# A change to a kernel

A Trainium2 kernel in raw Bass. Each change is traced through the code before it is run; then its result is given, and at the end why.

## The inputs

From the reference program:

~~~python
D_MODEL = 1024
BATCH = 1
SEQ = 512
DEPTH = 2
DEC_BATCH = 1
DEC_SEQ = 1024
PAST_LEN = 128
EPS = 1e-6
N_EVEN = (DEPTH + 1) // 2
N_ODD = DEPTH // 2
W_A = D_MODEL
S5_GROUP = 16
S5_GROUPS = W_A // S5_GROUP
S5_STATE = 64
MLA_HEADS = D_MODEL // 128
MLA_NOPE = 128
MLA_ROPE = 64
MLA_V = 128
W_B = MLA_HEADS * MLA_V
Q_LORA = (3 * D_MODEL) // 8
KV_LORA = D_MODEL // 4
ROPE_THETA = 10000.0
Q_BLOCK = 128
MLA_SCALE = (MLA_NOPE + MLA_ROPE) ** -0.5
W_C = D_MODEL
MLSTM_HEADS = 4
MLSTM_DH = W_C // MLSTM_HEADS
CONV_WIDTH = 3
CONV_PAD = CONV_WIDTH // 2
W_D = D_MODEL
GLA_HEADS = 4
GLA_DK_TOTAL = W_D // 2
GLA_DK = GLA_DK_TOTAL // GLA_HEADS
GLA_DV = W_D // GLA_HEADS
GATE_RANK = 16
GATE_TAU = 16.0
CHUNK = 64
EVEN_SPLITS = (W_A, W_A, Q_LORA, KV_LORA, MLA_ROPE, W_B)
IN_EVEN = sum(EVEN_SPLITS)
ODD_SPLITS = (W_C, W_C, W_C, W_C, 4 * MLSTM_HEADS, GLA_DK_TOTAL, GLA_DK_TOTAL, W_D, W_D, 2 * GATE_RANK)
IN_ODD = sum(ODD_SPLITS)
F32 = jnp.float32
~~~

The reference program's inputs, by name, type and shape:

~~~text
x_prompt: float32 [1, 512, 1024]
x_sample: float32 [1, 1024, 1024]
pre_norm: float32 [2, 1024]
post_norm: float32 [2, 1024]
e_w_in: float32 [1, 1024, 3776]
e_lam_re: float32 [1, 2, 64, 64]
e_lam_im: float32 [1, 2, 64, 64]
e_log_dt: float32 [1, 2, 64]
e_b_re: float32 [1, 2, 64, 64, 16]
e_b_im: float32 [1, 2, 64, 64, 16]
e_c_re: float32 [1, 2, 64, 16, 64]
e_c_im: float32 [1, 2, 64, 16, 64]
e_d_skip: float32 [1, 1024]
e_w_glu: float32 [1, 1024, 1024]
e_q_norm: float32 [1, 384]
e_w_uq: float32 [1, 384, 1536]
e_kv_norm: float32 [1, 256]
e_w_ukv: float32 [1, 256, 2048]
e_w_out: float32 [1, 2048, 1024]
o_w_in: float32 [1, 1024, 7216]
o_conv_w: float32 [1, 3, 1024]
o_conv_b: float32 [1, 1024]
o_w_q: float32 [1, 4, 256, 256]
o_w_k: float32 [1, 4, 256, 256]
o_gate_b: float32 [1, 16]
o_c_norm: float32 [1, 1024]
o_w_gate2: float32 [1, 2, 16, 512]
o_gate2_b: float32 [1, 2, 512]
o_d_norm: float32 [1, 1024]
o_w_out: float32 [1, 2048, 1024]
~~~

## The kernel

This version passes the check below. Parts that the changes do not touch are left out, as marked.

~~~python
from contextlib import ExitStack
import math
import numpy as np
import concourse.bass as bass
from concourse import mybir
F32 = mybir.dt.float32
F32R = mybir.dt.float32r
# ... lines 8 to 13 stand in the diff
LP, LS = 512, 1024
T = LP + LS
NT = T // P
SEQS = ((0, LP), (LP, LS))
EPS = 1e-6
W256 = 256
IN_EVEN = 3776
E_U, E_ZA, E_CQ, E_ZB = 0, 1024, 2048, 2752
QL, KVL, ROPE = 384, 256, 64
CW = QL + KVL + ROPE
HEADS, NOPE, VD = 8, 128, 128
MLA_SCALE = (NOPE + ROPE) ** -0.5
G5, GC, ST = 64, 16, 64
CH = 8
NCS, NCP = LS // CH, LP // CH
IN_ODD = 7216
O_U, O_V, O_O, O_Z, O_G, O_Q, O_K, O_VD, O_ZD, O_LR = 0, 1024, 2048, 3072, 4096, 4112, 4624, 5136, 6160, 7184
MH, MD = 4, 256
GH, GK, GV = 4, 128, 256
def bc(ap, dim, n):
    a = ap.unsqueeze(dim)
    shape = list(a.shape)
    shape[dim] = n
    return a.broadcast_to(shape)
class Stage:
    def __init__(self, nc, tag):
        self.nc, self.tag, self.ctx, self.sems = nc, tag, ExitStack(), []
    def __enter__(self):
        return self
    def __exit__(self, *a):
        self.over()
# ... lines 45 to 56 left out
    def sb(self, name, shape, dt=F32):
        return self.ctx.enter_context(self.nc.sbuf_tensor(f"{self.tag}_{name}", shape, dt))
    def ps(self, name, shape):
        return self.ctx.enter_context(self.nc.psum_tensor(f"{self.tag}_{name}", shape, F32))
    def sem(self, name):
        self.sems.append(self.ctx.enter_context(self.nc.semaphore(f"{self.tag}_{name}")))
        return self.sems[-1]
# ... lines 64 to 115 left out
def even_front(nc, d, after):
    NPAIR = G5 // 2
    Q = 2 * NPAIR
# ... lines 119 to 146 left out
    with Stage(nc, "ef") as s:
        hhi = s.sb("hhi", [P, KT, T], F32R)
        hlo = s.sb("hlo", [P, KT, T], F32R)
# ... lines 150 to 153 left out
        ident = s.sb("ident", [P, P])
# ... lines 155 to 187 left out
        small = area[:, pbase:pbase + 15 * Q].rearrange("p (k q) -> p k q", k=15)
# ... lines 189 to 197 left out
        after.bank = pb
# ... lines 199 to 216 left out
        with s.block() as block:
            @block.sync
            def _(sp):
# ... lines 220 to 266 left out
                sp.dma_start(ident[:, :], d["ident"][:, :]).then_inc(const_in, 16)
# ... lines 268 to 273 left out
                for k, name in enumerate(("lam_re", "lam_im", "log_dt")):
                    sp.dma_start(small[:, k, :].rearrange("p (a b) -> p a b", a=2), d[name]).then_inc(s5_in, 16)
# ... lines 276 to 351 left out
            def _(act):
# ... lines 353 to 451 left out
                act.activation(small[:, 3, :], small[:, 2, :], ACT.Exp).then_inc(sin_out, 1)
                done = catch_up(5, done)
                act.wait_ge(sin_in, 1)
                act.activation(small[:, 6, :], small[:, 4, :], ACT.Exp).then_inc(sin_out, 1)
                done = catch_up(6, done)
                act.wait_ge(sin_in, 2)
                act.activation(small[:, 9, :], small[:, 7, :], ACT.Sin).then_inc(sin_out, 1)
                act.activation(small[:, 10, :], small[:, 8, :], ACT.Sin).then_inc(sin_out, 1)
# ... lines 460 to 496 left out
            def _(dve):
# ... lines 498 to 503 left out
                def mean(i):
                    dve.wait_ge(sq_done, i + 1)
                    dve.tensor_scalar(ss[i % 4][:, 1:2], ss[i % 4][:, 0:1], 1.0 / D, EPS, ALU.mult, ALU.add).then_inc(ms_done, 1)
# ... lines 507 to 530 left out
                def sm(k):
                    return keep[:, :] if k == 15 else small[:, k, :]
                dve.wait_ge(s5_in, 80)
                dve.wait_ge(sin_out, 1)
                link(tt(ident2[:, :], ident[0:2 * GC, 0:GC], ident[0:2 * GC, GC:2 * GC], ALU.add))
# ... lines 536 to 539 left out
                link(dve.tensor_scalar(sm(11), sm(5), 1.0 / TWO_PI, MAGIC, ALU.mult, ALU.add))
                link(dve.tensor_scalar(sm(11), sm(11), MAGIC, None, ALU.subtract))
                for c in (C1, C2, C3):
                    link(dve.scalar_tensor_tensor(sm(5), sm(11), -c, sm(5), ALU.mult, ALU.add))
# ... lines 544 to 546 left out
                link(dve.tensor_scalar(sm(8), sm(8), -1.0, math.pi / 2, ALU.mult, ALU.add))
                dve.sem_inc(sin_in, 1)
                dve.wait_ge(sin_out, 4)
                def cmul(out, a, b, t):
# ... lines 551 to 555 left out
                    link(tt(out[1], t[2], t[3], ALU.add))
# ... lines 557 to 564 left out
                link(tt(pw[0][:, 1:2, :], small[:, 6:7, :], small[:, 10:11, :], ALU.mult))
                link(tt(pw[1][:, 1:2, :], small[:, 6:7, :], small[:, 9:10, :], ALU.mult))
                powers(pw, (1, 2, 4))
                lr, li, nr, ni = sm(0), sm(1), sm(12), pw[1][:, 1, :]
                link(dve.tensor_scalar(nr, pw[0][:, 1, :], 1.0, None, ALU.subtract))
                link(tt(sm(2), lr, lr, ALU.mult))
                link(tt(sm(3), li, li, ALU.mult))
                link(tt(sm(2), sm(2), sm(3), ALU.add))
                link(dve.reciprocal(sm(3), sm(2)))
                for a, x, y, op in ((13, (nr, lr), (ni, li), ALU.add), (14, (ni, lr), (nr, li), ALU.subtract)):
# ... lines 575 to 581 left out
                turn1 = [small[:, k:k + 1, :] for k in (10, 9)]
                un = [small[:, k:k + 1, :] for k in (7, 8)]
# ... lines 584 to 591 left out
                coef = [small[:, k:k + 1, :].broadcast_to([P, CH, Q]) for k in (13, 14)]
# ... lines 593 to 595 left out
                for x, op in ((0, ALU.subtract), (1, ALU.add)):
# ... lines 597 to 603 left out
                def inputs(b):
# ... lines 605 to 617 left out
                    for x, op in ((0, ALU.subtract), (1, ALU.add)):
                        dve.wait_ge(bp_mul, 4 * b + 3 + x)
                        tt(out[x], out[x], tmp[x], op).then_inc(bp_done, 1)
                def outputs(b):
# ... lines 622 to 634 left out
                    for x, op in ((0, ALU.subtract), (1, ALU.add)):
                        dve.wait_ge(cp_mul, 4 * b + 3 + x)
                        tt(out[x], out[x], tmp[x], op).then_inc(cp_done, 1)
                def turns(b):
# ... lines 639 to 641 left out
                    for dr in range(2):
# ... lines 643 to 654 left out
                        for x, op in ((0, ALU.subtract), (1, ALU.add)):
# ... lines 656 to 660 left out
                def rotate(b, j):
# ... lines 662 to 676 left out
                    for x, op in ((0, ALU.add), (1, ALU.subtract)):
# ... lines 678 to 681 left out
                def scan(b):
                    dve.wait_ge(rho_done, 4 * (b + 1))
                    dve.wait_ge(rot_done, 4 * (b + 1))
                    for x in range(2):
                        z = flat(zz[:, x, :, :, :])
                        dve.tensor_tensor_scan(z, flat(rho), z, 0.0, ALU.mult, ALU.add).then_inc(scan_done, 1)
                def lag_rows(b):
# ... lines 689 to 693 left out
                    for j in range(2):
                        dve.scalar_tensor_tensor(mid[:, j, :], ident2[:, :], dsk[:, 4 * b + 2 * j:4 * b + 2 * j + 1], k4[:, j, 0:GC],
                                                 ALU.mult, ALU.add).then_inc(mid_done, 1)
                    dve.wait_ge(mid_done, 2 * (b + 1))
                    tt(rows[:, :, 7, :], mid[:, :, :], k4[:, :, 2 * TC - GC:2 * TC], ALU.add).then_inc(row_done, 1)
# ... lines 699 to 731 left out
            def _(pe):
                def flip(i):
# ... lines 734 to 736 left out
                    for k in range(KT):
                        mm = pe.transpose(tp[i % 2][:, k * P:(k + 1) * P], xt[i % 4][:, k * P:(k + 1) * P], ident[:, :])
# ... lines 739 to 753 left out
                def bt_flip(b):
                    for j in range(2):
# ... lines 756 to 760 left out
                        for x in range(4):
                            mm = pe.transpose(pb[j][:, x * P:(x + 1) * P], bp[:, x // 2, x % 2, j, :], ident[:, :])
# ... lines 763 to 851 left out
def glu(nc, d, start, after):
# ... lines 853 to 857 left out
    with Stage(nc, "gl") as s:
# ... lines 859 to 893 left out
        with s.block() as block:
            @block.sync
            def _(sp):
# ... lines 897 to 923 left out
                for g in range(4, TG):
# ... lines 925 to 935 left out
                    if g == TG - 2:
# ... lines 937 to 941 left out
                        for x in range(2):
                            sp.dma_start(after.pos[:, x, :], d["rope_fm"][x][:, LP:T]).then_inc(after.pos_in, 16)
# ... lines 944 to 1012 left out
            def _(dve):
# ... lines 1014 to 1018 left out
                def normed(i):
                    a = acc[i % 2]
                    for x, n in enumerate((QL, KVL)):
                        dve.wait_ge(ss_mm, 2 * i + x + 1)
                        dve.tensor_scalar(a[:, cut(x)], a[:, cut(x)], 1.0 / n, EPS, ALU.mult, ALU.add).then_inc(ms_done, 1)
# ... lines 1024 to 1088 left out
def attention(nc, d, ahead, start):
# ... lines 1090 to 1133 left out
    with Stage(nc, "at") as s:
        chi, clo = s.sb("chi", [P, KC, T], F32R), s.sb("clo", [P, KC, T], F32R)
# ... lines 1136 to 1138 left out
        assert ahead.bytes <= 4 * (2 * KC * T + 2 * KC * P + 3 * 4 * VD)
        ident = s.sb("ident", [P, P])
        st = [s.sb(f"st{u}", [P, 4]) for u in range(3)]
        qnh, qnl, qr, knh, knl, krh, krl = (s.sb(x, [P, T], F32R) for x in ("qnh", "qnl", "qr", "knh", "knl", "krh", "krl"))
# ... lines 1143 to 1146 left out
        with Stage(nc, "ap") as o_:
            o_.sb("latents", [P, 2, KC, 512])
            kr2 = o_.sb("kr2", [P, 2, T])
# ... lines 1150 to 1153 left out
        qrr = s.sb("qrr", [P, T])
# ... lines 1155 to 1197 left out
        with s.block() as block:
            @block.sync
            def _(sp):
# ... lines 1201 to 1244 left out
                sp.dma_start(ident[:, :], d["ident"][:, :]).then_inc(const_in, 16)
# ... lines 1246 to 1281 left out
            def _(pool):
# ... lines 1283 to 1304 left out
                def query_split(h, long):
                    t = slice(LP, T) if long else slice(0, LP)
# ... lines 1307 to 1423 left out
            def _(dve):
# ... lines 1425 to 1433 left out
                def key_rope(i):
# ... lines 1435 to 1440 left out
                    tt(kr2[:, 0, t], kr2[:, 0, t], kr2[:, 1, t], ALU.add).then_inc(kr_done, 1)
                def query_rope(x):
# ... lines 1443 to 1453 left out
                    tt(r1[u][:, :], r1[u][:, :], r2[u][:, :], ALU.add).then_inc(rope_done, 1)
# ... lines 1455 to 1520 left out
            def _(pe):
# ... lines 1522 to 1587 left out
                def turn(n, g):
# ... lines 1589 to 1591 left out
                    for c in range(4):
                        mm = pe.transpose(ring[slot["t", n, g] % 3][:, c * P:(c + 1) * P], pr[n % 3][:, (4 * g + c) * P:(4 * g + c + 1) * P], ident[:, :])
# ... lines 1594 to 1700 left out
class CellStart:
    G0 = 5
    CHUNK = (1, 2, 0)
    def __init__(self, nc, outer):
        with Stage(nc, "mw") as s:
# ... lines 1706 to 1710 left out
            self.ahi, self.alo = (s.sb(x, [P, 2, T], F32R) for x in ("ahi", "alo"))
# ... lines 1712 to 1718 left out
def out_projection(nc, d, tag, pre, post, segments, even, odd=None):
# ... lines 1720 to 1729 left out
    with Stage(nc, tag) as s:
# ... lines 1731 to 1783 left out
        with s.block() as block:
            @block.sync
            def _(sp):
# ... lines 1787 to 1821 left out
                for m in range(2, total):
                    if m > NT1:
                        tile(m)
                    if odd and m == total - 3:
                        sp.dma_start(hident[:, :], d["ident"][:, :]).then_inc(hc_in, 16)
# ... lines 1827 to 1912 left out
            def _(dve):
                def scale(i):
                    st = hss[i % 2]
                    dve.wait_ge(odd.sq_done, i + 1)
                    dve.tensor_scalar(st[:, 1:2], st[:, 0:1], 1.0 / D, EPS, ALU.mult, ALU.add).then_inc(odd.ms_done, 1)
# ... lines 1918 to 1935 left out
                for x, out, m in segs:
# ... lines 1937 to 1939 left out
                    dve.tensor_scalar(st[:, 1:2], st[:, 0:1], 1.0 / D, EPS, ALU.mult, ALU.add).then_inc(ms_done, 1)
# ... lines 1941 to 1947 left out
                    dve.tensor_tensor(xt[u][:, :], xt[u][:, :], tmp[:, :], ALU.add).then_inc(out_ready, 1)
# ... lines 1949 to 2014 left out
def even_out_projection(nc, d, ahead, odd):
    out_projection(nc, d, "eo", ahead, d["post_norm"][0],
                   ((d["x_prompt"], d["x1"][0:LP, :], 0, LP // P), (d["x_sample"], d["x1"][LP:T, :], LP // P, LS // P)), True, odd)
def odd_front(nc, d, start, cell):
    w = d["o_w_in"].rearrange("(k p) n -> p k n", p=P)
    gw = d["gate_w"].rearrange("(k p) n -> p k n", p=P)
    head = [[("q", h), ("k", h), ("vd", 2 * h), ("vd", 2 * h + 1), ("zd", 2 * h), ("zd", 2 * h + 1)] for h in range(GH)]
# ... lines 2022 to 2024 left out
    home = {"g": "gg", "q": "qkd", "k": "qkd", "zd": "kn", "u": "uc", "o": "za", "z": "zb"}
# ... lines 2026 to 2041 left out
            outs.append(("t", n - 1))
    if turned(NG - 1):
        outs.append(("t", NG - 1))
    place = {x: i for i, x in enumerate(outs)}
    stored = [0] * 4
    landed = {}
    for i, x in enumerate(outs):
        if not (x[0] == "g" and turned(x[1])):
            stored[i % 4] += 1
        landed[x] = (i % 4, 16 * stored[i % 4])
    total_out = list(stored)
    START, SPAN = 18, 29
    TAIL = START + GH * SPAN + 1
    BW = 32
    def slot(n):
        h, r = divmod(n - START, SPAN)
        return (h, r) if 0 <= h < GH else (None, None)
    bwd = [(n, n - 1, n == (t0 + ln) // P - 1) for t0, ln in SEQS for n in range((t0 + ln) // P - 1, t0 // P, -1)]
    fwd = [(n, n + 1, n == t0 // P) for t0, ln in SEQS for n in range(t0 // P, (t0 + ln) // P - 1)]
    steps = [(1,) + x for x in bwd] + [(0,) + x for x in fwd]
    NS = len(steps)
    NBW = len(bwd)
    fstep = {x[1]: m for m, x in enumerate(steps) if x[0] == 0}
    source = {x[2]: m for m, x in enumerate(steps) if x[0] == 0}
    def flips(r):
        if 9 <= r < 9 + NBW // 2:
            return [2 * (r - 9) + a for a in range(2)]
        return [fstep[r - 14]] if r - 14 in fstep else []
    def products(r):
        return flips(r - 1)
    with Stage(nc, "og") as s:
# ... lines 2073 to 2079 stand in the diff
        zg = [s.sb(f"zg{u}", [P, 2, P]) for u in range(2)]
        s.sb("h0lo", [P, 4, KT, P], F32R)
        wraw = s.sb("wraw", [P, KT, P])
        ident, m_f, m_b = (s.sb(n, [P, P]) for n in ("ident", "m_f", "m_b"))
        y = [s.sb(f"y{u}", [P, GV]) for u in range(2)]
        small = s.sb("small", [P, 128])
        s.sb("w0", [P, 2, KT, P], F32R)
        yo = [s.sb(f"yo{u}", [P, 2, P]) for u in range(2)]
        kt = [s.sb(f"kt{u}", [P, P]) for u in range(2)]
        cs = s.sb("cs", [P, MH, 2, NT, 2])
        cw = s.sb("cw", [P, 8, 4])
        s.sb("gap", [P, 32])
        s.sb("wst", [P, 4, 2, 512])
        area = s.sb("area", [P, 5 * T])
        v = s.sb("v", [P, NT, GV])
        sb_ = s.sb("sb", [P, NT, GV])
        h1hi, h1lo, h2hi = (s.sb(n, [P, KT, 4 * P], F32R) for n in ("h1hi", "h1lo", "h2hi"))
# ... lines 2097 to 2109 stand in the diff
        w2hi, w2lo, w3hi, w3lo = (w23[:, a, :, :] for a in range(4))
        whi, wlo = (w0hi, w1hi, w2hi, w3hi), (w0lo, w1lo, w2lo, w3lo)
        q, k_, q1, k1, x = (area[:, i * T:(i + 1) * T] for i in range(5))
        sf = [sb_[:, n, :] for n in (LP // P - 1, NT - 1)]
        def column_of(w_, k, f):
            return w_[:, f // 4, f % 4, :] if buf(k) == 1 else w_[:, f, :]
        def raw_of(k):
            if k in ahead:
                return ahead[k]
            r = wraw[:, :, :]
            return r.rearrange("p (a k) n -> p a k n", a=2) if buf(k) == 1 else r
        vs = [t_[:, 6 * i:6 * i + 6, :].rearrange("p n c -> p (n c)") for t_ in (v, sb_) for i in range(2)]
        g_i, g_f, g_x, g_l, g_c, g_m, g_e, g_one = (t_[0:64, :] for t_ in (q, k_, q1, k1, x, e[:, :], vs[0], vs[1]))
        cu = [area[:, u * 2 * T:(u + 1) * 2 * T].rearrange("p (k t) -> p k t", k=2) for u in range(2)]
        ca = [t_[:, :, :].rearrange("p n c -> p (n c)").rearrange("p (k t) -> p k t", k=2) for t_ in (sb_, v)]
        xt = [area[:, u * D:(u + 1) * D] for u in range(4)]
        hf = [area[:, (4 + u) * D:(5 + u) * D] for u in range(2)]
        sq = area[:, 6 * D:7 * D]
        ring = [s.ps(f"ring{k}", [P, 512]) for k in range(3)]
        pk = s.ps("pk", [P, 1024])
        po = s.ps("po", [P, 1024])
        pa = s.ps("pa", [P, 512])
        cell.bank = [pk[:, 0:512], pk[:, 512:1024], po[:, 0:512], po[:, 512:1024], pa[:, :]]
        tp = [pk, po]
        kb = [pk[:, 0:512], pk[:, 512:1024]]
        ob = [po[:, 0:512], po[:, 512:1024]]
        const_in, mask_in = s.sem("const_in"), s.sem("mask_in")
        x_in, sq_done, ms_done, rt_done, rs_done = start.x_in, start.sq_done, start.ms_done, start.rt_done, start.rs_done
        xn_done, tp_done, hf_done, hi_done, lo_done = start.xn_done, start.tp_done, start.hf_done, start.hi_done, start.lo_done
# ... lines 2139 to 2145 stand in the diff
            s.sem(n) for n in ("kt_mm", "kt_done", "kv_mm", "tv_done", "state_done", "dec_done"))
        a_mm, am_mul, am_done, o_mm, osq_done, oms_done, ort_done, ors_done, y_done, y_mm, yo_done = (
            s.sem(n) for n in ("a_mm", "am_mul", "am_done", "o_mm", "osq_done", "oms_done", "ort_done", "ors_done", "y_done", "y_mm", "yo_done"))
        z_in = [s.sem(f"z_in{u}") for u in range(2)]
        y_out = [s.sem(f"y_out{u}") for u in range(2)]
        gz_done, gin, chain, gate_in, gate_out, gt_mm, col_done, m_out, cs_out = (
            s.sem(n) for n in ("gz_done", "gin", "chain", "gate_in", "gate_out", "gt_mm", "col_done", "m_out", "cs_out"))
        cw_in, tap1, tap2, tap3, a_done = (s.sem(n) for n in ("cw_in", "tap1", "tap2", "tap3", "a_done"))
        cu_in = [s.sem(f"cu_in{u}") for u in range(2)]
        a_out = [s.sem(f"a_out{u}") for u in range(2)]
        def chunks(t):
            return t.rearrange("p (n t) -> p n t", t=P)
        with s.block() as block:
            @block.sync
            def _(sp):
                def x_load(i):
                    if i == NT0:
                        for u in range(2):
                            sp.wait_ge(start.x1_done[u], start.x1_total[u])
                    if i >= NT0 + 4:
                        sp.wait_ge(tp_done, i - 3)
                    sp.dma_start(xt[i % 4], d["x1"][i * P:(i + 1) * P, :]).then_inc(x_in[i % 4], 16)
                def w_load(k):
                    sp.wait_ge(wlo_done, k)
                    kind, i = tiles[k]
                    sp.dma_start(wraw[:, :, :],
                                 w[:, :, column[kind] + i * P:column[kind] + (i + 1) * P]).then_inc(w_in, 16)
                def wait_tile(kind, i):
                    k = tiles.index((kind, i))
                    for c in range(3):
                        n = order.index((k, c))
                        slot_, value = landed[("t", n) if turned(n) else ("g", n)]
                        sp.wait_ge(out_done[slot_], value)
# ... lines 2179 to 2191 stand in the diff
                def head_load(h):
                    wait_tile("q", h)
                    wait_tile("k", h)
                    if h:
                        sp.wait_ge(o_mm, NT * h)
                    else:
                        sp.wait_ge(lo_done, NT)
                        sp.wait_ge(hi_done, NT)
                    sp.dma_start(q, d["qkd"][h * GK:(h + 1) * GK, :]).then_inc(qk_in, 16)
                    sp.dma_start(k_, d["qkd"][(GH + h) * GK:(GH + h + 1) * GK, :]).then_inc(qk_in, 16)
                    for a in range(2):
                        wait_tile("vd", 2 * h + a)
                    sp.dma_start(v[:, :, :], d["tmo"][:, h * GV:(h + 1) * GV].rearrange("(n p) c -> p n c", p=P)).then_inc(v_in, 16)
                def z_load(h, n):
                    g = h * NT + n
                    if n == 0:
                        for a in range(2):
                            wait_tile("zd", 2 * h + a)
                    if g >= 2:
                        sp.wait_ge(yo_done, 2 * (g - 1))
                    sp.dma_start(zg[g % 2][:, :, :], d["kn"][h * GV:(h + 1) * GV, n * P:(n + 1) * P].rearrange("(a p) t -> p a t", p=P)).then_inc(z_in[g % 2], 16)
                def y_store(h, n):
                    g = h * NT + n
                    sp.wait_ge(yo_done, 2 * (g + 1))
                    sp.dma_start(d["yt"][D + h * GV:D + (h + 1) * GV, n * P:(n + 1) * P].rearrange("(a p) t -> p a t", p=P),
                                 yo[g % 2][:, :, :]).then_inc(y_out[g % 2], 16)
                def heads_over():
                    sp.wait_ge(o_mm, NT * GH)
                    sp.wait_ge(qk_done, 4 * GH)
                def gates_load():
                    heads_over()
                    sp.wait_ge(gz_done, 3)
                    for dr in range(2):
                        r = slice(dr * BW, dr * BW + MH)
                        sp.dma_start(g_i[r, :], d["gg"][8 * dr:8 * dr + MH, :]).then_inc(gin, 16)
                        sp.dma_start(g_f[r, :], d["gg"][8 * dr + MH:8 * dr + 2 * MH, :]).then_inc(gin, 16)
# ... lines 2228 to 2256 left out
                sp.dma_start(ident[:, :], d["ident"][:, :]).then_inc(const_in, 16)
# ... lines 2258 to 2264 left out
                for n in range(6, NG):
# ... lines 2266 to 2268 left out
                    h, r = slot(n)
                    if n == START - 6:
                        gate_load(0)
                    if r == 0:
                        head_load(h)
                    if r == 8 and h + 1 < GH:
                        gate_load(h + 1)
                    if r is not None and 14 <= r < 14 + NT:
                        z_load(h, r - 14)
                    if r is not None and 17 <= r < 17 + NT:
                        y_store(h, r - 17)
                    if n == TAIL:
                        gates_load()
                    if n == TAIL + 10:
                        gates_store()
                        conv_load(0)
                        conv_load(1)
                    if n > TAIL + 10 and (n - TAIL - 10) % 5 == 0 and (n - TAIL - 10) // 5 <= MH:
                        h = (n - TAIL - 10) // 5 - 1
                        conv_store(h)
                        if h + 2 < MH:
                            conv_load(h + 2)
                        if h + 1 == MH:
                            cell_load()
                for u in range(2):
                    sp.wait_ge(y_out[u], 16 * GH * NT // 2)
                    sp.wait_ge(a_out[u], 16 * MH // 2)
                sp.wait_ge(cs_out, 16)
            @block.gpsimd
            def _(pool):
# ... lines 2299 to 2305 stand in the diff
                                       hhi[i // 4][:, :, i % 4 * P:(i % 4 + 1) * P].bitcast(F32), ALU.subtract).then_inc(lo_done, 1)
                done = 4
                for n in range(NG):
# ... lines 2309 to 2314 stand in the diff
                        pool.memset(g_i, 0.0).then_inc(gz_done, 1)
                        pool.memset(g_f, 0.0).then_inc(gz_done, 1)
                        pool.memset(gbias[:, :], 0.0).then_inc(gz_done, 1)
                        pool.memset(g_one, 1.0).then_inc(gz_done, 1)
                        pool.memset(g_x, 0.0).then_inc(gz_done, 1)
                        pool.memset(g_c, 0.0).then_inc(gz_done, 1)
                        pool.memset(g_m, 0.0).then_inc(gz_done, 1)
            @block.scalar
            def _(act):
                def w_hi(k):
                    if k in ahead:
                        act.wait_ge(start.w23_in[k], 16)
                    else:
                        act.wait_ge(w_in, 16 * (k - 2))
                    if k >= 4:
                        act.wait_ge(grp_done, last_group[before(k)])
                    act.activation(whi[buf(k)], raw_of(k), ACT.Copy).then_inc(whi_done, 1)
                def square(i):
                    act.wait_ge(x_in[i % 4], 16 * (i // 4 + 1))
                    if i:
                        act.wait_ge(sq_done, i)
                    act.activation(sq, xt[i % 4], ACT.Square, accum_out=ss[i % 4][:, 0:1]).then_inc(sq_done, 1)
                def root(i):
                    act.wait_ge(ms_done, i + 1)
                    act.activation(ss[i % 4][:, 2:3], ss[i % 4][:, 1:2], ACT.Sqrt).then_inc(rt_done, 1)
                def h_hi(i):
                    act.wait_ge(hf_done, 2 * (i + 1))
                    act.activation(hhi[i // 4][:, :, i % 4 * P:(i % 4 + 1) * P], hf[i % 2].rearrange("p (k t) -> p k t", k=KT), ACT.Copy).then_inc(hi_done, 1)
                def store(i):
                    kind, n = outs[i]
                    k, c = order[n]
# ... lines 2346 to 2355 left out
                    row = (GH + j if name == "k" else j) * P
                    act.dma_start(d[home[name]][row:row + P, c * 512:(c + 1) * 512], src[:, :]).then_inc(out_done[i % 4], 16)
                def evac(x):
# ... lines 2359 to 2371 left out
                    act.activation(stage[i % 4][:, :], ring[i % 3][:, :] if i else start.first, func, scale=GK ** -0.5 if name == "q" else 1.0).then_inc(evac_done, 1)
# ... lines 2373 to 2381 left out
                def weights_out(h, i):
                    a, c = divmod(i, 3)
                    act.wait_ge(pre_mm, 6 * h + i + 1)
# ... lines 2385 to 2512 left out
            def _(dve):
                tt = dve.tensor_tensor
                def mean(i):
                    dve.wait_ge(sq_done, i + 1)
                    dve.tensor_scalar(ss[i % 4][:, 1:2], ss[i % 4][:, 0:1], 1.0 / D, EPS, ALU.mult, ALU.add).then_inc(ms_done, 1)
# ... lines 2518 to 2530 left out
                def negatives(h, i):
# ... lines 2532 to 2539 left out
                    dve.tensor_scalar(x[:, c * 512:(c + 1) * 512], kb[i % 2], b2[h % 2][:, a:a + 1], 0.0, ALU.add, ALU.min).then_inc(x_done, 1)
                def cumulate(h, a):
                    dve.wait_ge(l_done, 2 * h + a + 1)
                    dve.wait_ge(x_done, 6 * h + 3 * a + 3)
                    for n in range(NT):
                        t = slice(n * P, (n + 1) * P) if a == 0 else slice((n + 1) * P - 1, n * P - 1 if n else None, -1)
                        dve.tensor_tensor_scan(x[:, t], x[:, t], e[:, t], 0.0, ALU.add, ALU.subtract).then_inc(cb_done, 1)
# ... lines 2547 to 2549 left out
                def weigh(h, a):
                    if a == 0:
                        dve.wait_ge(qk_in, 32 * (h + 1))
# ... lines 2553 to 2557 left out
                def advance(h, m):
# ... lines 2559 to 2566 left out
                        dve.tensor_copy(state[g % 2][:, :], tv[g % 2][:, :]).then_inc(state_done, 1)
                    else:
                        dve.scalar_tensor_tensor(state[g % 2][:, :], state[(g - 1) % 2][:, :], dc[:, a, 0, n:n + 1], tv[g % 2][:, :],
                                                 ALU.mult, ALU.add).then_inc(state_done, 1)
                def mask(h, n):
                    g = h * NT + n
                    u = g % 2
                    dve.wait_ge(a_mm, g + 1)
                    if g >= 2:
                        dve.wait_ge(o_mm, g - 1)
                    tt(am[u][:, 0, :], pa[:, 0:P], m_f[:, :], ALU.mult).then_inc(am_mul, 1)
                    tt(am[u][:, 1, :], pa[:, P:2 * P], m_b[:, :], ALU.mult).then_inc(am_mul, 1)
                    dve.wait_ge(am_mul, 2 * (g + 1))
                    tt(am[u][:, 0, :], am[u][:, 0, :], am[u][:, 1, :], ALU.add).then_inc(am_done, 1)
                def finish(h, n):
                    g = h * NT + n
                    u = g % 2
                    dve.wait_ge(y_mm, g + 1)
                    dve.wait_ge(z_in[u], 16 * (g // 2 + 1))
                    if g >= 2:
                        dve.wait_ge(y_out[u], 16 * (g // 2))
                    for a in range(2):
                        dve.scalar_tensor_tensor(yo[u][:, a, :], ob[u][:, GV + a * P:GV + (a + 1) * P], gain[:, 2 * h + a:2 * h + a + 1],
                                                 zg[u][:, a, :], ALU.mult, ALU.mult).then_inc(yo_done, 1)
                def root_mean(h, n):
                    g = h * NT + n
                    w_ = st[g % 2]
                    dve.wait_ge(osq_done, g + 1)
                    dve.tensor_scalar(w_[:, 1:2], w_[:, 0:1], 1.0 / GV, EPS, ALU.mult, ALU.add).then_inc(oms_done, 1)
                    dve.wait_ge(ort_done, g + 1)
                    dve.reciprocal(w_[:, 3:4], w_[:, 2:3]).then_inc(ors_done, 1)
# ... lines 2598 to 2603 stand in the diff
                for i in range(NT0, NT + 1):
                    if i + 1 < NT:
                        mean(i + 1)
                    if i < NT:
                        scale(i)
                    if i == NT0 + 1:
                        dve.wait_ge(const_in, 32)
# ... lines 2611 to 2619 stand in the diff
                                negatives(h, 3 * a + c)
                            if r % 4 == 1:
                                cumulate(h, a)
                        if r in (3, 7):
                            weigh(h, r // 4)
                        for m in products(r):
                            advance(h, m)
                        if 0 <= i < NT:
                            mask(h, i)
                        if 1 <= i < NT + 1:
                            root_mean(h, i - 1)
                        if 2 <= i < NT + 2:
                            finish(h, i - 2)
                links = [0]
                def link(ins):
                    links[0] += 1
                    ins.then_inc(chain, 1)
                    dve.wait_ge(chain, links[0])
                dve.wait_ge(gz_done, 7)
                dve.wait_ge(gin, 96)
                link(dve.tensor_scalar(g_f, g_f, gbias[:, 1:2], None, ALU.add))
                link(dve.tensor_scalar(g_i, g_i, gbias[:, 0:1], None, ALU.add))
                link(dve.scalar_tensor_tensor(g_l, g_f, -1.0, g_f, ALU.mult, ALU.min))
                dve.sem_inc(gate_in, 1)
                dve.wait_ge(gate_out, 2)
                link(dve.tensor_scalar(g_f, g_f, 0.0, None, ALU.min))
                link(tt(g_f, g_f, g_l, ALU.subtract))
                runs = [(slice(dr * BW, dr * BW + MH), slice(t0, t0 + ln) if dr == 0 else slice(t0 + ln - 1, t0 - 1 if t0 else None, -1))
                        for dr in range(2) for t0, ln in SEQS]
                for r, t in runs:
                    link(dve.tensor_tensor_scan(g_x[r, t], g_one[r, t], g_f[r, t], 0.0, ALU.mult, ALU.add))
# ... lines 2651 to 2654 left out
                link(tt(g_e, g_m, g_x, ALU.add))
# ... lines 2656 to 2661 left out
                for h in range(MH):
# ... lines 2663 to 2668 left out
                    for k in range(2):
                        dve.wait_ge(tap1, 2 * h + k + 1)
                        for t0, ln in SEQS:
                            a, z_ = t0, t0 + ln
                            dve.scalar_tensor_tensor(acc[:, k, a + 1:z_], u_[:, k, a:z_ - 1], cw[:, 2 * h + k, 0:1], acc[:, k, a + 1:z_],
                                                     ALU.mult, ALU.add).then_inc(tap2, 1)
                    for k in range(2):
                        dve.wait_ge(tap2, 4 * h + 2 * k + 2)
                        for t0, ln in SEQS:
                            a, z_ = t0, t0 + ln
                            dve.scalar_tensor_tensor(acc[:, k, a:z_ - 1], u_[:, k, a + 1:z_], cw[:, 2 * h + k, 2:3], acc[:, k, a:z_ - 1],
                                                     ALU.mult, ALU.add).then_inc(tap3, 1)
# ... lines 2681 to 2688 left out
            def _(pe):
                def flip(i):
                    pe.wait_ge(xn_done, i + 1)
                    if i >= NT0 + 2:
                        pe.wait_ge(hf_done, 2 * (i - 1))
                    for k in range(KT):
                        mm = pe.transpose(tp[i % 2][:, k * P:(k + 1) * P], xt[i % 4][:, k * P:(k + 1) * P], ident[:, :])
                    mm.then_inc(tp_done, 1)
                def group(n, part=(0, KT)):
                    k, c = order[n]
                    i = place[("g", n)]
                    if part[0] == 0:
                        pe.wait_ge(wlo_done, k + 1)
                        pe.wait_ge(lo_done, 4 * (c + 1))
                        if i >= 3:
                            pe.wait_ge(evac_done, i - 2)
                    out = ring[i % 3][:, :]
                    for f in range(*part):
                        ah, al = column_of(whi[buf(k)], k, f), column_of(wlo[buf(k)], k, f)
                        bh, bl = (t_[c][:, f, :] if c else t_[0][:, :, f, :] for t_ in (hhi, hlo))
                        pe.matmul(out, ah, bh, start=(f == 0), stop=False)
                        pe.matmul(out, ah, bl, start=False, stop=False)
                        mm = pe.matmul(out, al, bh, start=False, stop=(f == KT - 1))
                    if part[1] < KT:
                        return
                    mm.then_inc(grp_done, 1)
                    if turned(n - 1):
                        turn_group(n - 1)
                def turn_group(n):
                    i, j = place[("t", n)], place[("g", n)]
                    pe.wait_ge(evac_done, max(j + 1, i - 2))
                    for b in range(4):
                        mm = pe.transpose(ring[i % 3][:, b * P:(b + 1) * P], stage[j % 4][:, b * P:(b + 1) * P], ident[:, :])
# ... lines 2722 to 2730 stand in the diff
                    elif h:
                        pe.wait_ge(tv_done, NS * h)
                    pe.matmul(kb[i % 2], w2[:, a, :], lr[:, c * 512:(c + 1) * 512], start=True, stop=True).then_inc(pre_mm, 1)
                def key_flip(h, m):
                    a, n, nx, first = steps[m]
                    g = h * NS + m
                    pe.wait_ge(qk_done, 4 * (h + 1))
                    if m < 2:
                        pe.wait_ge(x_done, 6 * (h + 1))
                    if g >= 2:
                        pe.wait_ge(tv_done, g - 1)
                    pe.transpose(kb[g % 2][:, 0:P], (k_ if a else k1)[:, n * P:(n + 1) * P], ident[:, :]).then_inc(kt_mm, 1)
                def key_value(h, m):
                    a, n, nx, first = steps[m]
                    g = h * NS + m
                    pe.wait_ge(v_in, 16 * (h + 1))
                    pe.wait_ge(kt_done, g + 1)
                    pe.matmul(kb[g % 2][:, P:P + GV], kt[g % 2][:, :], v[:, n, :], start=True, stop=True).then_inc(kv_mm, 1)
                def scores(h, n):
                    g = h * NT + n
                    if g:
                        pe.wait_ge(am_done, g)
                    tc = slice(n * P, (n + 1) * P)
                    pe.matmul(pa[:, 0:P], k1[:, tc], q1[:, tc], start=True, stop=True)
                    pe.matmul(pa[:, P:2 * P], k_[:, tc], q[:, tc], start=True, stop=True).then_inc(a_mm, 1)
                def outputs(h, n):
                    g = h * NT + n
                    u = g % 2
                    pe.wait_ge(am_done, g + 1)
                    if g >= 2:
# ... lines 2761 to 2772 left out
                def turn(h, n):
# ... lines 2774 to 2776 left out
                    for a in range(2):
                        mm = pe.transpose(ob[u][:, GV + a * P:GV + (a + 1) * P], y[u][:, a * P:(a + 1) * P], ident[:, :])
                    mm.then_inc(y_mm, 1)
                def gate_flip(x_):
                    if x_ == 0:
                        pe.wait_ge(gate_in, 2)
                        pe.wait_ge(tv_done, NS * GH)
                    else:
                        pe.wait_ge(gate_out, 3)
                        pe.wait_ge(yo_done, 2 * GH * NT)
                    for n in range(NT):
                        mm = pe.transpose((pk, po)[x_][:, n * 64:(n + 1) * 64], (g_c, g_e)[x_][:, n * P:(n + 1) * P], ident[0:64, 0:64])
# ... lines 2789 to 2832 left out
                def project(g):
                    i, wc, tc = cell.part(g)
                    if g == 0:
                        pe.wait_ge(cell.first_lo, 2)
                        pe.wait_ge(col_done, 2)
                        pe.wait_ge(am_done, NT * GH)
# ... lines 2839 to 2848 left out
def mlstm(nc, d, ahead, start):
# ... lines 2850 to 2897 left out
    with Stage(nc, "mh") as s:
        qh, ql, kh, kl = (s.sb(x, [P, 2, T], F32R) for x in ("qh", "ql", "kh", "kl"))
# ... lines 2900 to 2907 left out
        small = s.sb("small", [P, D])
        ident, sq = small[:, 0:P], small[:, P:P + MD]
        cs = small[:, 384:576].rearrange("p (h x n d) -> p h x n d", h=MH, x=2, d=2)
        st = small[:, 576:624].rearrange("p (a n) -> p a n", a=4)
        gain, den = small[:, 624:632], [small[:, 632 + 6 * u:638 + 6 * u] for u in range(2)]
        s.sb("first", [P, 5 * D])
        pp1 = [s.sb(f"pp1{j}", [P, 5 * P]) for j in range(4)]
        ozl = s.sb("input", [P, 2, 2, T])
# ... lines 2916 to 2926 left out
        v_in = [s.sem(f"v_in{x}") for x in range(2)]
# ... lines 2928 to 2943 left out
        with s.block() as block:
            @block.sync
            def _(sp):
# ... lines 2947 to 2968 left out
                def v_load(h, seg):
# ... lines 2970 to 2972 left out
                    sp.dma_start(v[seg][:, :, 0:MD], d["tmo"][t0:t0 + nb * P, D + h * MD:D + (h + 1) * MD].rearrange("(n p) c -> p n c", p=P)
                                 ).then_inc(v_in[seg], 16)
# ... lines 2975 to 2995 left out
                for dst, src in ((ident, d["ident"]), (upto, d["upto"]), (frm, d["downto"])):
                    sp.dma_start(dst[:, :], src[:, :]).then_inc(const_in, 16)
                sp.dma_start(small[:, 384:576], d["k2"][0:P, 0:MH * 4 * NT]).then_inc(const_in, 16)
# ... lines 2999 to 3037 left out
            def _(pool):
# ... lines 3039 to 3046 left out
                def masked(k):
# ... lines 3048 to 3052 left out
                    for dr, m in ((0, upto), (1, frm)):
                        pool.tensor_tensor(md[k % 2][:, dr, :], mb[seg][:, dr, j * P:(j + 1) * P], m[:, :], ALU.add).then_inc(md_done, 1)
# ... lines 3055 to 3073 left out
            def _(act):
# ... lines 3075 to 3124 left out
                for h in range(MH):
# ... lines 3126 to 3133 left out
                    else:
                        act.activation(small[:, 644:645], ident[:, 0:1], ACT.Sqrt)
# ... lines 3136 to 3163 left out
            def _(dve):
# ... lines 3165 to 3185 left out
                def outputs(g):
# ... lines 3187 to 3200 left out
                    dve.scalar_tensor_tensor(hh[:, n, :], pf[u][:, 1, 0:MD], w[:, 5:6], hh[:, n, :], ALU.mult, ALU.add).then_inc(hf_done, 1)
                def means(h, seg):
                    t = slice(number(seg, 0), number(seg, 0) + SEGS[seg][1])
                    dve.wait_ge(sq_done, NH * h + (8 if seg == 0 else NH))
                    dve.tensor_scalar(st[:, 1, t], st[:, 0, t], 1.0 / MD, EPS, ALU.mult, ALU.add).then_inc(ms_done, 1)
# ... lines 3206 to 3209 left out
                def last_mean(i):
                    n = number(1, i)
                    dve.wait_ge(sq_done, NH * MH - 3 + i)
                    dve.tensor_scalar(st[:, 1, n:n + 1], st[:, 0, n:n + 1], 1.0 / MD, EPS, ALU.mult, ALU.add).then_inc(ms_done, 1)
# ... lines 3214 to 3267 left out
            def _(pe):
# ... lines 3269 to 3304 left out
                def products(g):
# ... lines 3306 to 3308 left out
                    if i == 0:
                        pe.wait_ge(v_in[seg], 16 * (h + 1))
# ... lines 3311 to 3319 left out
                def turn(g):
# ... lines 3321 to 3323 left out
                    for x in range(2):
                        mm = pe.transpose(ring[slot["t", g] % 4][:, x * P:(x + 1) * P], hh[:, n, x * P:(x + 1) * P], ident[:, :])
# ... lines 3326 to 3356 left out
def odd_out_projection(nc, d, ahead):
    out_projection(nc, d, "oo", ahead, d["post_norm"][1],
                   ((d["x1"][0:LP, :], d["y_prompt"], 0, LP // P), (d["x1"][LP:T, :], d["y_sample"], LP // P, LS // P)), False)
# ... lines 3360 to 3384 left out
INPUTS = {
# ... lines 3386 to 3392 left out
    "o_w_gate2": (1, 2, 16, GH * GK), "o_gate2_b": (1, 2, GH * GK), "o_d_norm": (1, D), "o_w_out": (1, 2 * D, D),
}
SCRATCH = {
    "u_s": (NCS, G5, CH, GC), "u_p": (NCP, G5, CH, GC),
    "za": (D, T), "zb": (D, T), "cq": (T, CW), "gt": (D, T), "yt": (2 * D, T), "x1": (T, D),
    "qn": (HEADS * NOPE, T), "qr": (HEADS * ROPE, T), "kn": (HEADS * NOPE, T), "kr": (P, T), "v": (T, HEADS * VD),
    "uc": (D, T), "tmo": (T, 5 * D), "qkd": (D, T), "at": (D, T), "lagrow": (G5, GC, 15 * GC), "cpow": (8, P, 2 * 2 * 4 * (CH + 1) * GC), "utd": (G5 // 2, P, 2 * (NCS + NCP)),
    "hst": (8, P, 2 * 2 * 4 * (NCS + NCP)), "gg": (P, T), "mrow": (8, T), "q2": (D, T), "k2": (D, T),
}
def constants():
# ... lines 3403 to 3408 left out
    return {
        "ident": np.eye(P, dtype=np.float32),
        "rope_tm": np.concatenate(half, 1),
        "rope_fm": np.stack([np.tile(h.T, (2, 1)) for h in half]),
# ... lines 3413 to 3417 left out
def laid_out(a):
# ... lines 3419 to 3425 left out
    return {
# ... lines 3427 to 3432 left out
        "d_skip": a["e_d_skip"].reshape(G5, GC).T,
# ... lines 3434 to 3437 left out
        "gate2_col": a["o_gate2_b"][0].reshape(2, GH, GK).transpose(1, 2, 0),
# ... lines 3439 to 3469 left out
~~~

## The check

Each version is built for the chip and then run in the instruction-level simulator with its race detector on. The run must end, and the outputs must be finite and agree with the reference within bounds. A version can fail by a data race, a semaphore race, a deadlock, NaN or inf, wrong values, a read of memory that it has not written, or a refusal by the build. The simulator fills memory that was never written with NaN and refuses most reads of bytes that still belong to an earlier tile.

## Change 1, to the kernel above

~~~diff
--- before.py
+++ after.py
@@ -8,6 +8,7 @@
 ALU = mybir.AluOpType
 ACT = mybir.ActivationFunctionType
 AX_X = mybir.AxisListType.X
+AX_XY = mybir.AxisListType.XY
 P = 128
 D = 1024
 KT = D // P
@@ -2073,7 +2074,7 @@
         s.sb("ahead", [P, 28 * D + 512])
         w23 = s.sb("w23", [P, 4, KT, P], F32R)
     with Stage(nc, "of") as s:
-        lr = s.sb("lr", [32, T])
+        lr = s.sb("lr", [96, T], F32R)
         am = [s.sb(f"am{u}", [P, 2, P]) for u in range(2)]
         s.sb("h0hi", [P, 4, KT, P], F32R)
         e = s.sb("e", [P, T])
@@ -2097,13 +2098,15 @@
         state = [s.sb(f"state{u}", [P, GV]) for u in range(2)]
         h2lo = s.sb("h2lo", [P, KT, 4 * P], F32R)
         tv = [s.sb(f"tv{u}", [P, GV]) for u in range(2)]
-        w2 = s.sb("w2", [32, 2, GK])
+        w2 = s.sb("w2", [96, 2, GK], F32R)
         gbias = s.sb("gbias", [64, 2])
+        w2raw = s.sb("w2raw", [96, GK])
         dc = small[:, 0:72].rearrange("p (a i n) -> p a i n", a=2, i=3)
         gcol, gain = (small[:, 72 + 8 * a:80 + 8 * a] for a in range(2))
         ss = [small[:, 88 + 4 * u:92 + 4 * u] for u in range(4)]
         b2 = [small[:, 104 + 2 * u:106 + 2 * u] for u in range(2)]
         st = [small[:, 108 + 4 * u:112 + 4 * u] for u in range(2)]
+        own = small[0:96, 116:118]
         hhi, hlo = (start.h0[0], h1hi, h2hi), (start.h0[1], h1lo, h2lo)
         (w0hi, w1hi), (w0lo, w1lo) = start.w01
         stage, ahead = start.stage, start.raw23
@@ -2139,7 +2142,8 @@
         w_in, whi_done, wlo_done, grp_done = start.w_in, start.whi_done, start.wlo_done, start.grp_done
         t_mm, evac_done = s.sem("t_mm"), s.sem("evac_done")
         out_done = [s.sem(f"out_done{k}") for k in range(4)]
-        lr_in, w2_set, w2_in, qk_in, v_in = (s.sem(n) for n in ("lr_in", "w2_set", "w2_in", "qk_in", "v_in"))
+        lr_in, lr_hi, lr_done, own_done, w2_in, w2_hi, w2_done, qk_in, v_in = (
+            s.sem(n) for n in ("lr_in", "lr_hi", "lr_done", "own_done", "w2_in", "w2_hi", "w2_done", "qk_in", "v_in"))
         pre_mm, abs_done, x_done, e_done, l_done, cb_done, d_done, ex_done, dc_done, qk_done = (
             s.sem(n) for n in ("pre_mm", "abs_done", "x_done", "e_done", "l_done", "cb_done", "d_done", "ex_done", "dc_done", "qk_done"))
         kt_mm, kt_done, kv_mm, tv_done, state_done, dec_done = (
@@ -2179,13 +2183,13 @@
                 def gate_load(h):
                     if h == 0:
                         wait_tile("g", 0)
-                        for a in range(2):
-                            sp.dma_start(lr[16 * a:16 * a + 16, :], d["gg"][16 + 16 * a:32 + 16 * a, :]).then_inc(lr_in, 16)
+                        for i in range(3):
+                            sp.dma_start(e[32 * i:32 * i + 32, :], d["gg"][16:48, :]).then_inc(lr_in, 16)
                     else:
-                        sp.wait_ge(pre_mm, 6 * h)
-                    sp.wait_ge(w2_set, 1)
-                    for a in range(2):
-                        sp.dma_start(w2[16 * a:16 * a + 16, a, :], d["o_w_gate2"][a, :, h * GK:(h + 1) * GK]).then_inc(w2_in, 16)
+                        sp.wait_ge(w2_done, 2 * h)
+                    for i in range(3):
+                        sp.dma_start(w2raw[32 * i:32 * i + 32, :],
+                                     d["o_w_gate2"][:, :, h * GK:(h + 1) * GK].rearrange("a r n -> (a r) n")).then_inc(w2_in, 16)
                     if h >= 2:
                         sp.wait_ge(x_done, 6 * (h - 1))
                     sp.dma_start(b2[h % 2][:, :], d["gate2_col"][h]).then_inc(w2_in, 16)
@@ -2299,7 +2303,6 @@
                 def w_lo(k):
                     pool.wait_ge(whi_done, k + 1)
                     pool.tensor_tensor(wlo[buf(k)], raw_of(k), whi[buf(k)].bitcast(F32), ALU.subtract).then_inc(wlo_done, 1)
-                pool.memset(w2[:, :, :], 0.0).then_inc(w2_set, 1)
                 for i in range(NT0, NT):
                     pool.wait_ge(hi_done, i + 1)
                     pool.tensor_tensor(hlo[i // 4][:, :, i % 4 * P:(i % 4 + 1) * P], hf[i % 2].rearrange("p (k t) -> p k t", k=KT),
@@ -2309,6 +2312,12 @@
                     while done < NW and done <= order[n][0] + 1:
                         w_lo(done)
                         done += 1
+                    if n == START - 4:
+                        pool.wait_ge(lr_in, 48)
+                        pool.tensor_copy(lr[:, :], e[0:96, :]).then_inc(lr_hi, 1)
+                        pool.wait_ge(lr_hi, 1)
+                        pool.tensor_tensor(lr[32:64, :], e[32:64, :], lr[32:64, :].bitcast(F32), ALU.subtract).then_inc(lr_done, 1)
+                        pool.wait_ge(lr_done, 1)
                     if n == TAIL:
                         pool.wait_ge(o_mm, NT * GH)
                         pool.wait_ge(qk_done, 4 * GH)
@@ -2598,6 +2607,16 @@
                 def w_lo(k):
                     dve.wait_ge(whi_done, k + 1)
                     tt(wlo[k], raw_of(k), whi[k].bitcast(F32), ALU.subtract).then_inc(wlo_done, 1)
+                def gate_weights(h):
+                    dve.wait_ge(w2_in, 64 * (h + 1))
+                    if h:
+                        dve.wait_ge(pre_mm, 6 * h)
+                    for a in range(2):
+                        dve.tensor_scalar(w2[:, a, :], w2raw[:, :], own[:, a:a + 1], None, ALU.mult).then_inc(w2_hi, 1)
+                    for a in range(2):
+                        dve.wait_ge(w2_hi, 2 * h + a + 1)
+                        dve.scalar_tensor_tensor(w2[64:96, a, :], w2raw[64:96, :], own[64:96, a:a + 1], w2[64:96, a, :].bitcast(F32),
+                                                 ALU.mult, ALU.subtract).then_inc(w2_done, 1)
                 w_lo(2)
                 w_lo(3)
                 mean(NT0)
@@ -2611,9 +2630,14 @@
                     if i > NT0:
                         gains(i - 1)
                 dve.wait_ge(mask_in, 48)
+                dve.tensor_reduce(own[:, :], ident[0:96, :].rearrange("p (g a r) -> p a g r", a=2, r=16), AX_XY, ALU.add).then_inc(own_done, 1)
+                dve.wait_ge(own_done, 1)
+                gate_weights(0)
                 for h in range(GH):
                     for r in range(SPAN):
                         i = r - 14
+                        if r == 12 and h + 1 < GH:
+                            gate_weights(h + 1)
                         if r in (0, 1, 4, 5):
                             a = r // 4
                             for c in ((0, 1), (2,))[r % 4]:
@@ -2722,9 +2746,9 @@
                     mm.then_inc(t_mm, 1)
                 def gates(h, i):
                     a, c = divmod(i, 3)
-                    pe.wait_ge(w2_in, 48 * (h + 1))
+                    pe.wait_ge(w2_done, 2 * (h + 1))
                     if h == 0:
-                        pe.wait_ge(lr_in, 32)
+                        pe.wait_ge(lr_done, 1)
                         pe.wait_ge(hf_done, 2 * NT)
                     if i >= 2:
                         pe.wait_ge(x_done, 6 * h + i - 1)
~~~

### Trace

1. Hunks in order.
 - `AX_XY`: a new axis constant.
 - `lr` goes from `[32, T]` to `[96, T]` F32R.
 - `w2` goes to `[96, 2, GK]` F32R. `w2raw` `[96, GK]` is added after `gbias`. `own = small[0:96, 116:118]` is a new view.
 - Semaphores: `w2_set` goes; `lr_hi, lr_done, own_done, w2_hi, w2_done` come.
 - `gate_load`: three copies of `gg[16:48]` into `e`, three of the gate weights into `w2raw`; later heads wait on `w2_done` instead of `pre_mm`.
 - Pool: the `memset` of `w2` goes; at `n == START - 4` it fills `lr` from `e`.
 - DVE: `gate_weights`, the `own` reduction, and calls before the loop and at `r == 12`.
 - PE `gates`: waits on `w2_done` and `lr_done`.

2. Space. The "of" stage can be added up, in bytes per partition: lr 6144, am 2048, h0hi 16384, e 6144, zg 2048, h0lo 16384, wraw 4096, ident/m_f/m_b 1536, y 2048, small 512, w0 8192, yo 2048, kt 1024, cs 768, cw 128, gap 128, wst 16384, area 30720. That makes 116736, exactly the "ahead" size `28 * D + 512` floats, so the offsets before `w23` stay put. Then v 12288, sb 12288, h1hi/h1lo/h2hi 49152, state 2048, h2lo 16384, tv 2048, w2 1024, gbias 8: 211976. `w2raw` adds 512: 212488, or about 212512 with padding after `gbias`. The Trainium skill's SBUF page gives about 208 KiB, 212992, usable. It fits with a few hundred bytes left, if almost nothing lies outside the stage. More partitions in `lr` and `w2` cost no bytes per partition.

3. Does the arithmetic hold? `lr` rows 0-31 and 64-95 get the rounded copy; rows 32-63 get `e - hi`. `w2` rows 0-63 get the rounded weight, rows 64-95 `raw * own - hi`. The K=96 product is hi·whi + lo·whi + hi·wlo, the same three terms as `group`.

4. Is `own` right? `(g a r)` with a=2, r=16 gives g=4 over 128 columns. Row p has its one at g=p//32, a=(p%32)//16. Row 0 gives (1,0), row 16 (0,1), row 80 (0,1). `gg[16:48]` puts a=0 in its first 16 rows and `"a r n -> (a r) n"` does the same for the weights. The other direction's rows become finite raw times 0, so the removed `memset` is replaced. Strides of a (16·512) and r (512) merge.

5. Is `ident` landed when DVE reduces it? `dve.wait_ge(const_in, 32)` runs at i=NT0+1. The rest of the `const_in` list is left out, but DVE also consumes the PE transposes made through `ident` before this point, so the order does not rest on that count alone. Columns 116-117 lie past `st`, which ends at 115. `own_done` is waited before the pointer-scalar reads, as the VectorE page requires for a same-engine read after write.

6. `w2_in` counts. Each head has 3·16 + 16 = 64. `gate_weights(0)` waits 64, head 1 128, head 3 256. Can a later head's DMA help to meet an earlier wait? SP waits `w2_done >= 2h` before head h's DMAs, and those increments follow DVE's wait for 64h. Closed. The same wait protects `w2raw` from overwrite: both `tensor_scalar` reads precede the last subtraction behind `w2_hi`.

7. `w2_hi`: head h reaches 2h+1 and 2h+2 from one in-order queue; waits are 2h+1 for a=0 and 2h+2 for a=1. `w2_done` reaches 2(h+1), the PE wait. Before overwriting `w2`, DVE waits `pre_mm >= 6h`: 6, 12, 18, all matmuls of the earlier heads. Closed.

8. `b2[h%2]` lost the stronger wait on `pre_mm`. For h=2, SP now has `w2_done >= 4` and `x_done >= 6`. Could another engine still read `b2[0]` through an absolute-value step? That step is left out. PE reuses `kb` after only `x_done >= 6h + i - 1`, so every reader of the same product must finish before `x_done`; the bias read belongs to that step. No printed line leaves it open. `negatives` sees `b2` landed through `pre_mm`, `w2_done` and `w2_in` 64.

9. `e` as staging. SP writes it after `wait_tile("g", 0)`; Pool waits `lr_in` 48, its full total. The gate chain overwrites `e` only for products after `pre_mm`, and PE's first one waits `lr_done`. The Pool copy is ordered before the subtraction by `lr_hi`, so all reads of `e` have ended. PE's single `lr_done` wait covers rows 0-31 and 64-95 too by that chain. The Pool page's warning about cores is met: the subtraction reads its own partitions, and a wait is present anyway.

10. Deadlock at the start? Pool stops at n=14 for `lr_in`; SP issues it at n=12 after the g tile is stored. Pool has by then issued `w_lo` up to `order[14][0] + 1`, so groups through 14 have their weights. DVE stops in `gate_weights(0)` after all scaling and `w_lo(3)`; no head work exists before START=18. SP reaches n=12 as before.

11. Deadlock at r=12? DVE in head h waits for SP's gate_load(h+1), issued at r=8. SP needs `w2_done >= 2(h+1)`, already given by the previous call, and `x_done >= 6h`, from head h-1. SP's earlier `head_load(h)` and `y_store` need only head h-1's DVE work; `z_load` starts at r=14. For the last pair, h=2 calls `gate_weights(3)`; h=3 calls none. `pre_mm` 6(h+1) needs gates that the DVE steps before r=12 already serve. No cycle.

12. Operands. The F32R matmul has K=96 from partition 0, M=128, N=512, one bank; both operands are written under F32R by compute. The DVE slices at 64:96 start inputs, pointer and output in one quadrant. Pool touches SBUF only. The reduction input is a four-dimensional view with fp32 output. `w2_set` has no printed user left.

13. Weighing. Every new count closes. The riskiest new access is the borrowing of `e`, closed by `pe.wait_ge(lr_done, 1)` ahead of the first product. The remaining doubts are the margin of a few hundred bytes and the left-out absolute-value lines. The forecast is a pass.

Verdict before the run: it passes the check (chance of passing: 84 in 100).

### Result

The version passed the check. It also gave the right result on a Trainium2 chip.

## Why change 1 passed

A near version failed with a data race:

~~~text
RaceCondition: Serialization hazard (Pool instruction with Q7 core 0 reading SBUF partitions 32-47 then Pool instruction with Q7 core 2 reading SBUF partitions 32-47): the earlier instruction is Pool instruction #237 and engine Pool is only synchronized with Pool instructions through #236 when the current instruction issues; two Q7 cores both reading, or both writing, the same 16 SBUF partitions at the same time can corrupt data and hang the Pool engine (seen on trn2 hardware). Make the Pool engine wait for the earlier instruction's completion before it issues the current one.
Earlier instruction:
[cut]
~~~

From that version to this one:

~~~diff
--- before.py
+++ after.py
@@ -2318,4 +2318,5 @@
                         pool.wait_ge(lr_hi, 1)
                         pool.tensor_tensor(lr[32:64, :], e[32:64, :], lr[32:64, :].bitcast(F32), ALU.subtract).then_inc(lr_done, 1)
+                        pool.wait_ge(lr_done, 1)
                     if n == TAIL:
                         pool.wait_ge(o_mm, NT * GH)
~~~

The easiest place to break was the Pool sequence at `n == START - 4`. The subtraction's operands `e[32:64, :]` and `lr[32:64, :]` start at partition 32. Pool cores count from the operand's start partition, so core 0 serves 32-47. The copy `e[0:96, :]` starts at 0, so core 2 serves those partitions there. Two changes of map follow: copy to subtraction, and subtraction to the next start-0 instruction, likely the following `w_lo(...)`.

`pool.wait_ge(lr_hi, 1)` covers the first. It also covers the read of copied bytes that another core wrote, a hazard the GPSIMD page states. `pool.wait_ge(lr_done, 1)` covers the second. The near version lacks only that line. Its message reports "Q7 core 0 reading SBUF partitions 32-47 then Pool instruction with Q7 core 2 reading SBUF partitions 32-47", with Pool synchronized only through #236. The message as printed does not name the line, but core 0 on partitions 32-47 means an operand that starts at 32, and the subtraction is the only printed Pool instruction with such operands; so #237 is the subtraction, and the line that the near version lacks is the wait on its completion.

The deciding rule, that two cores must not read or write the same 16 partitions at once, comes from the message. In-order issue on Pool is not completion. The `w2_in`, `w2_hi`, `w2_done` and `pre_mm` counts also recount correctly. The chip run gave the right result.

The trace in hindsight. The forecast was right, but no step closed the deciding risk. Step 9 says "the subtraction reads its own partitions"; counted from start 32, core 0 reads 32-47, which core 2 wrote in the copy, so the `lr_hi` wait was needed rather than spare. Step 9 never looks at Pool's own `lr_done` wait or at the start-0 instruction after it. Step 13 ranks "the borrowing of `e`" as riskiest; the near run points to the core map after the subtraction instead. The margin doubt in step 2 is settled: the build accepted the layout. Step 8 rested on left-out absolute-value lines and step 9 partly on left-out gate lines; the pass found no race there. Step 5 rested on a left-out `const_in` list.

To carry over. When a change adds a Pool compute instruction whose operands start at another partition than its neighbours', map the cores from each start and check for a completion wait both before and after it, even where both instructions only read the shared partitions.
